# A change to a kernel

A Trainium2 kernel in raw Bass. Each change is traced through the code before it is run; then its result is given, and at the end why.

## The inputs

From the reference program:

~~~python
D_MODEL = 1024
BATCH = 1
SEQ = 512
DEPTH = 1
MEM_LEN = 256
EPS = 1e-6
SSD_INNER = 2 * D_MODEL
SSD_HEAD_DIM = 64
SSD_HEADS = SSD_INNER // SSD_HEAD_DIM
SSD_GROUPS = 4
SSD_HPG = SSD_HEADS // SSD_GROUPS
SSD_STATE = 128
SSD_CONV = 5
SSD_CHUNK = 128
SSD_XBC = SSD_INNER + 2 * SSD_GROUPS * SSD_STATE
ATTN_HEAD_DIM = 64
ATTN_Q_HEADS = D_MODEL // ATTN_HEAD_DIM
ATTN_KV_HEADS = 4
ATTN_GQA = ATTN_Q_HEADS // ATTN_KV_HEADS
ATTN_WIDTH = ATTN_Q_HEADS * ATTN_HEAD_DIM
ATTN_KV_WIDTH = ATTN_KV_HEADS * ATTN_HEAD_DIM
ATTN_WINDOW = 128
ATTN_BLOCK = 128
ROPE_THETA = 10000.0
XATTN_HEADS = 4
XATTN_HEAD_DIM = D_MODEL // XATTN_HEADS
FFN_HIDDEN = ((8 * D_MODEL + 3 * 256 - 1) // (3 * 256)) * 256
IN_SPLITS = (SSD_INNER, SSD_XBC, SSD_HEADS, SSD_HEADS, ATTN_WIDTH, ATTN_KV_WIDTH, ATTN_KV_WIDTH, 2 * D_MODEL)
IN_WIDTH = SSD_INNER + SSD_XBC + 2 * SSD_HEADS + ATTN_WIDTH + 2 * ATTN_KV_WIDTH + 2 * D_MODEL
D_MIX = D_MODEL
HGRN_W = D_MIX // 2
HGRN_HEADS = 4
def setup_inputs(seed=0):
    out = dict(first_inputs(seed))
    for name, value in second_inputs(seed + 1).items():
        if name != "x":
            out[name + "_2"] = value
    return out
def setup_inputs(seed=0):
    import zlib
    import numpy as np
    out = dict(_drawn_inputs(seed))
    spreads = {}
    factors = {'ssd_norm_g': 4.028,
     'attn_sink': 8.0,
     'norm_xattn_g': 8.0,
     'norm_mem_g': 8.0,
     'norm_ffn_g': 2.973,
     'ffn1_norm_2': 5.291,
     'mix_norm_2': 2.78,
     'lb_param_2': 8.0,
     'hgrn_out_norm_2': 8.0,
     'xattn_norm_2': 8.0,
     'mem_norm_2': 8.0,
     'ffn2_norm_2': 22.592,
     'final_norm_2': 8.077}
    for name, (base, spread) in spreads.items():
        noise = np.random.default_rng([zlib.crc32(name.encode()), seed]).standard_normal(out[name].shape)
        drawn = base * np.exp(spread * noise) if base else spread * noise
        out[name] = __import__('jax').numpy.asarray(drawn.astype(out[name].dtype))
    for name, factor in factors.items():
        out[name] = (out[name] * factor).astype(out[name].dtype)
    return out
~~~

## The kernel

This version passes the check below. Parts that the changes do not touch are left out, as marked.

~~~python
from contextlib import ExitStack
import concourse.bass as bass
from concourse import mybir
F32 = mybir.dt.float32
F32R = mybir.dt.float32r
I32 = mybir.dt.int32
ACT = mybir.ActivationFunctionType
ALU = mybir.AluOpType
AX = mybir.AxisListType
P = 128
S = 512
BASE = 17408
EPS = 1e-6
# ... lines 14 to 22 left out
class Counts:
    def __init__(self, make):
        self.make, self.sems, self.count, self.when, self.latest, self.full = make, {}, {}, {}, {}, False
    def up(self, engine, name, events, by):
        if name not in self.sems:
            self.sems[name] = self.make("s_" + name)
        self.count[name] = self.count.get(name, 0) + by
        for event in events:
            self.when[event] = (self.sems[name], self.count[name])
        if by == 1:
            self.latest[engine] = (self.sems[name], self.count[name])
        return self.sems[name], by
    def at(self, *event):
        if event not in self.when:
            assert not self.full, event
            return NONE
        return self.when[event]
    def mark(self, engine, label):
# ... lines 41 to 46 left out
    def wait_ge(self, sem, n):
        if n and self.seen.get(id(sem), 0) < n:
            self.seen[id(sem)] = n
            self.engine.wait_ge(sem, n)
# ... lines 51 to 59 left out
    def new(self, *key):
        self.use[key] = self.n
        self.n += 1
# ... lines 63 to 65 left out
def build(nc, io, scr):
    with ExitStack() as ctx:
# ... lines 68 to 72 left out
        at = T.at
# ... lines 74 to 88 left out
        acc = at_kb(114, [P, S], name="acc")
# ... lines 90 to 148 left out
        qb_, ke, kN = (at_kb(192 + 2 * i, [P, S], name="hw") for i in range(3))
        state = [None] + [at_kb(198 + 0.5 * i, [P, P], name="state") for i in range(3)]
        lvl = at_kb(199.5, [P, 7, P], name="lvl")
        osq = at_kb(203, [P, S], name="osq")
# ... lines 153 to 155 left out
        main, side = Ring(bank[0:4]), Ring(bank[4:8])
        tmp = Ring([at_kb(106 + i * 2, [P, S], name="T") for i in range(4)])
        zb = Ring([at_kb(kb, [P, S], name="zb") for kb in (139, 155)])
        W = Ring([at_kb(182 + 2 * i, [P, S], name="W") for i in range(3)])
        def V(name, i=0, n=1):
            o = VEC[name] + i
            return vec[:, o:o + n]
        def free(ring, name, n):
            return at(name, "free", n - len(ring.tiles)) if n >= len(ring.tiles) else NONE
        def v4(ap):
            return ap.rearrange("p (c t) -> p c t", c=4)
        def v8(ap):
            return ap.rearrange("p (h d) -> p h d", h=8)
        def b64(ap):
            return ap.unsqueeze(2).to_broadcast([P, 8, 64])
# ... lines 171 to 180 stand in the diff
        for i in range(2):
            weights(f"q{i}", columns("w_in", i, 5184), 8, "mix")
        weights("k", [(io["w_in"], 6208, 256)], 8, "mix")
        weights("v", [(io["w_in"], 6464, 256)], 8, "mix", nat=True)
        for i in range(4):
            weights(f"xs{i}", columns("w_in", i, 2048), 8, "mix", "pool")
        weights("C", columns("w_in", 9), 8, "mix", "pool")
        weights("B", columns("w_in", 8), 8, "mix", "pool")
        weights("dt", [(io["w_in"], 5120, 64)], 8, "mix", "pool", nat=True)
        for n, c0 in (("ga", 7744), ("gs", 6720)):
            for i in range(2):
                weights(f"{n}{i}", columns("w_in", i, c0), 8, "mix")
# ... lines 193 to 202 left out
        for i in range(2):
            weights(f"xq1{i}", columns("w_xattn_q", i), 8, "xat")
        for i in range(4):
            weights(f"mkv2{i}", columns("w_kv_mem_2", i), 8, "m2", nat=i >= 2, ntok=256)
        for i in range(2):
            weights(f"xo1{i}", columns("w_xattn_out", i), 8, "xo1")
        def ffn_weights(tag, g, gc, u, uc, down):
            for i in range(11):
                weights(f"{tag}{i}", [(io[g], gc + 256 * i, 256), (io[u], uc + 256 * i, 256)], 8, tag)
            for i in range(2):
                weights(f"{tag}d{i}", columns(down, i), 22, "h" + tag)
        ffn_weights("fa", "w_ffn_in", 0, "w_ffn_in", 2816, "w_ffn_out")
        ffn_weights("fb", "ffn1_gate_2", 0, "ffn1_up_2", 0, "ffn1_down_2")
# ... lines 216 to 222 stand in the diff
            weights(f"xo2{i}", columns("w_o_mem_2", i), 8, "xo2")
        ffn_weights("fc", "ffn2_gate_2", 0, "ffn2_up_2", 0, "ffn2_down_2")
        NS = len(slots)
        X8h, X8l = [xh[:, k, :] for k in range(8)], [xl[:, k, :] for k in range(8)]
        OPERAND = {n: (X8h, X8l) for n in ("mix", "xat", "fa", "fb", "mix2", "xat2", "fc")}
# ... lines 228 to 237 left out
        def step(kind, *args):
            ORDER.append((kind, args))
# ... lines 240 to 259 left out
        def flush():
            while jobs or aged:
                pump()
            settle()
# ... lines 264 to 274 left out
        def run_beside(points):
            point()
            for g in list(beside):
                g[2] += g[1] / points
                while g[2] >= 1 and g in beside:
                    g[2] -= 1
                    if next(g[0], "end") == "end":
                        beside.remove(g)
        def start(gen, rate):
            beside.append([gen, rate, 0.0])
            return beside[-1]
        def drain(g):
            if g in beside:
# ... lines 288 to 297 stand in the diff
                    step("mm", name, j, m)
                    if i == g["ids"][-1]:
                        evict(m)
                    if m == (g["M"] - 1) // 2:
                        pump()
                    run_beside(g["M"])
                if j == 0 and late:
                    late.pop(0)()
        def square(tag, k):
            tmp.new("sq", tag, k)
            step("square", tag, k)
        def norm(tag, lag=1):
            def first():
# ... lines 311 to 319 left out
        def residual(tag, base):
            def evict(m):
                k = base + m
                step("residual", tag, k)
                if tag != "fin":
                    step("x_split", tag, k)
                    soon(1, "x_lo", tag, k)
                square(tag, k)
                if tag == "fb":
                    square("fb2", k)
            return evict
# ... lines 331 to 357 left out
        def ev_q(base):
            def evict(m):
# ... lines 360 to 409 left out
        def ev_conv(j):
            step("conv_in", j)
            def conv():
                tmp.new("ac", j)
                step("conv", j)
                def silu():
# ... lines 416 to 418 left out
                    def turn():
# ... lines 420 to 424 left out
        def ev_gate(key, base):
            def evict(m):
# ... lines 427 to 447 left out
        def ev_ba(base):
            def evict(m):
# ... lines 450 to 527 left out
        def ev_z(g):
            def evict(m):
# ... lines 530 to 537 left out
        def memory(tag, runs):
# ... lines 539 to 549 left out
            def ev(kind, i):
                def evict(m):
# ... lines 552 to 569 left out
        for _ in range(3):
# ... lines 571 to 577 left out
        def ev_bs(base):
            def evict(m):
# ... lines 580 to 588 left out
        def cross(tag, out, filler):
# ... lines 590 to 609 left out
            first = start(heads((0, 1)), 2)
            gemm(f"xq{tag}1", lambda m: step("xq_out", tag, 4 + m))
            drain(first)
            second = start(heads((2, 3)), 2 if filler else 4)
            if filler:
                memory(2, second)
                drain(second)
# ... lines 617 to 623 left out
        def ffn(tag, out):
            if tag == "fb":
                def first():
# ... lines 627 to 631 left out
                    def both():
# ... lines 633 to 635 left out
                        def scale():
# ... lines 637 to 647 left out
            for i in range(11):
                def evict(m, i=i):
# ... lines 650 to 657 left out
            for b in range(2):
                gemm(f"{tag}d{b}", residual(out, 4 * b))
# ... lines 660 to 663 left out
        step("mark", "mixer2")
        step("bounds")
        def ev_f(m):
            step("f_out", m)
            def job():
                tmp.new("f", m)
# ... lines 670 to 676 stand in the diff
            def evict(m):
                step("h_out", kind, m)
# ... lines 679 to 689 stand in the diff
            def conv():
                tmp.new("uc", m)
                step("u_conv", m)
            jobs.append(conv)
        def ev_b(m):
            tmp.new("b", m)
            step("b_out", m)
            soon(1, "b_split", m)
# ... lines 698 to 764 stand in the diff
        settle()
        for k in (0, 3, 6):
            step("fin_gain", k)
        side.new("rms", "fin")
        tmp.new("diag", "fin")
        step("rms", "fin")
        side.new("spread", "fin")
        step("mark", "Rfin")
# ... lines 773 to 778 left out
        RNS = {tag: (Rn1, 1.0 / 1024) for tag in ("xat", "fa", "fb", "xat2", "fc", "fin")}
        RNS.update({"mix": (Rn, 1.0 / 1024), "mix2": (Rn, 1.0 / 1024), "m1": (Rmn, 1.0 / 1024), "m2": (Rmn, 1.0 / 1024),
                    "h": (small[:, 20:24], 1.0 / 128)})
        RES = {"mix": (None, None, "mix"), "xat": ("bs", None, "xat"), "fa": ("heads1", None, "ffn"),
# ... lines 783 to 787 left out
        LEVEL = (64, 32, 16, 8, 4, 2, 1)
        ON_POOL = (0, 3, 6)
        ENGINES = ("pe", "act", "dve", "pool")
        def tensor(e, w):
            def up(name, *events):
                return T.up("pe", name, events, 1)
            def mm(out, l, r, start, stop, skip=False):
                return e.matmul(out, l, r, start=start, stop=stop, skip_group_check=skip)
            def weight_tile(name, j, m):
                g = G[name]
                i, n = g["ids"][j], g["n"]
                u, b = main(name, m)
                h, l = whi[i % NH], wlo[i % NH]
                xh_, xl_ = OPERAND[g["X"]]
                out = b[:, 0:n] if g["nat"] else b[:, 0:g["ntok"]]
                last = i == g["ids"][-1]
                w.wait_ge(*at("w lo", i))
# ... lines 805 to 820 stand in the diff
                    ins.then_inc(*up("gemm", ("full", name, m), ("w used", i)))
                elif last:
                    ins.then_inc(*up("gemm", ("full", name, m)))
                elif m == g["M"] - 1:
                    ins.then_inc(*up("gemm", ("w used", i)))
            def column_sums(b, sums, width):
                for c in range(width // P):
                    ins = mm(b[:, c:c + 1], sums[:, chunk(c)], ones[:, 0:1], True, True)
                return ins
            def rms(*tag):
                u, b = side("rms", *tag)
                sums, width = SUMS[tag[0]]
                w.wait_ge(*at("cst"))
                w.wait_ge(*free(side, "side", u))
                w.wait_ge(*at("sum", *tag, 7) if tag[0] != "h" else at("h sq", tag[1]))
                column_sums(b, sums, width).then_inc(*up("rms_sum", ("rms sum", *tag)))
# ... lines 837 to 839 left out
            def spread(tag):
# ... lines 841 to 845 left out
                mm(b[:, 0:width], ones, t[:, 0:width], True, True).then_inc(
# ... lines 847 to 859 left out
            def p_turn(i, j):
# ... lines 861 to 866 left out
                ins.then_inc(*up("p_turn", ("p turn", i, j)))
# ... lines 868 to 877 left out
            def turn(j):
# ... lines 879 to 884 left out
                ins.then_inc(*up("turn", ("turn", j)))
# ... lines 886 to 901 left out
            def state_(g, i):
# ... lines 903 to 907 left out
                mm(b[:], BN[:, g, chunk(c)], xw[i % 2][:], True, True).then_inc(*up("state", ("state", g, i)))
            def decay(g, c, half):
                if half == 0:
# ... lines 911 to 914 left out
                    mm(b[:, 0:P], BT[:, g, chunk(c)], CT[:, g, chunk(c)], True, True).then_inc(
# ... lines 916 to 940 left out
            def across_(g, c):
                for d, H in ((0, HF[c]), (1, HB[c])):
# ... lines 943 to 947 left out
                    mm(b[:], CT[:, g, chunk(c)], H[:], True, True).then_inc(*up("off", ("off", g, c, d)))
            def y_turn(j):
# ... lines 950 to 955 left out
                ins.then_inc(*up("y_turn", ("y turn", j)))
# ... lines 957 to 966 left out
            def x_turn(tag, h, t):
                u, b = side("xt", tag, h, t)
                w.wait_ge(*free(side, "side", u))
                w.wait_ge(*at("x scale", tag, h))
                for qb in range(4):
                    ins = e.transpose(b[:, chunk(qb)], xp[h % 2][:, qb, chunk(t)], ident)
                ins.then_inc(*up("x_turn", ("x turn", tag, h, t)))
# ... lines 974 to 982 left out
            def diagonal(h):
# ... lines 984 to 989 left out
                ins.then_inc(*up("level", ("diagonal", h)))
            def select(h, li):
                u, b = side("lv", h, li)
                n, t = W(h, li)
                w.wait_ge(*free(side, "side", u))
                w.wait_ge(*at("level k", h, li))
                w.wait_ge(*at("level q", h, li))
                for c in range(4):
                    ins = mm(b[:, chunk(c)], t[:, chunk(c)], t[:, chunk(c)], True, True)
                ins.then_inc(*up("level", ("level", h, li), ("W", "free", n)))
            def ke_turn(h):
                u, b = side("ke", h)
                w.wait_ge(*free(side, "side", u))
                w.wait_ge(*at("ke", h))
                for c in range(3):
                    ins = e.transpose(b[:, chunk(c)], ke[:, chunk(c)], ident)
                ins.then_inc(*up("h_tail", ("ke turn", h)))
            def h_states(h):
# ... lines 1008 to 1011 left out
                for c in range(3):
                    ins = mm(b[:, chunk(c)], kN[:, chunk(c)], vi[:, c, chunk(h)], True, True)
                ins.then_inc(*up("h_tail", ("h states", h)))
            def h_read(h):
                u, o = side("ho", h)
# ... lines 1017 to 1019 left out
                w.wait_ge(*at("qb", h))
                for c in range(4):
                    ins = mm(o[:, chunk(c)], vi[:, c, chunk(h)], SC[h % 2][:, c, :], True, c == 0)
# ... lines 1023 to 1029 stand in the diff
                mm(b[:], ones, osq[:], True, True).then_inc(*up("h_tail", ("h spread", h)))
            does = {"mm": weight_tile, "rms": rms, "two_rms": two_rms, "spread": spread, "scores": scores, "p_turn": p_turn,
# ... lines 1032 to 1038 stand in the diff
                elif kind in does:
                    does[kind](*args)
        def scalar(e, w):
            def up(name, *events):
                return T.up("act", name, events, 1)
            def copy(out, in_, scale=None):
                if scale is None:
                    return e.activation(out, in_, ACT.Copy)
                return e.activation(out, in_, ACT.Copy, scale=scale)
            def first():
                w.wait_ge(*at("vec"))
                copy(nsink[:], V("sink", 0, 16), -1.0).then_inc(*up("nsink", ("nsink",)))
            def weight(i):
                pieces, k, lo = slots[i]
# ... lines 1053 to 1056 left out
                copy(whi[i % NH][:, :, 0:n], raw[i % NR][:, :, 0:n]).then_inc(*up("w_hi", ("w hi", i)))
            def x_split(tag, k):
                label, scale, gain = RES[tag]
# ... lines 1060 to 1068 left out
                copy(xh[:, k, :], xT[:, k, :], g).then_inc(*up("x_hi", ("x hi", tag, k)))
            def square(tag, k):
# ... lines 1071 to 1083 left out
                e.activation(t[:, 0:wide], src, ACT.Square, scale=gain).then_inc(*up("square", ("square", tag, k)))
            def rms(*tag):
                rn, scale = RNS[tag[0]]
                w.wait_ge(*at("rms mean", *tag))
                e.activation(rn, rn, ACT.Sqrt).then_inc(*up("rms_sqrt", ("rms sqrt", *tag)))
            def two_rms():
                rms("fb")
                w.wait_ge(*at("rms2 mean"))
                e.activation(Rn2, Rn2, ACT.Sqrt).then_inc(*up("rms_sqrt", ("rms2 sqrt",)))
            def spread(tag):
# ... lines 1094 to 1104 left out
                copy(out[:, 0:width], b[:, 0:width]).then_inc(*up("R", ("R", tag), ("side", "free", u)))
            def q_out(k):
                u, b = main(f"q{k // 4}", k % 4)
                w.wait_ge(*at("full", f"q{k // 4}", k % 4))
                copy(q[:, k, :], b[:]).then_inc(*up("q_out", ("q out", k), ("main", "free", u)))
            def k_out(m):
                u, b = main("k", m)
                w.wait_ge(*at("full", "k", m))
                copy(kr[:, m, :], b[:]).then_inc(*up("q_out", ("q out", 8 + m), ("main", "free", u)))
            def v_out(m):
                u, b = main("v", m)
                w.wait_ge(*at("full", "v", m))
                w.wait_ge(*at("rn", "mix"))
                copy(v[:, m, :], b[:, 0:256], Rn[:, m:m + 1]).then_inc(*up("v_out", ("v out", m), ("main", "free", u)))
# ... lines 1119 to 1127 left out
            def p_turn(i, j):
# ... lines 1129 to 1131 left out
                w.wait_ge(*at("p turn", i, j))
                if i:
                    w.wait_ge(*at("pv", i - 1))
                copy(pt[j][:], b[:]).then_inc(*up("o_out", ("pt", i, j), ("side", "free", u)))
# ... lines 1136 to 1152 left out
            def turn(j):
# ... lines 1154 to 1249 left out
            def y_scale(g):
                w.wait_ge(*at("y mean", g))
                e.activation(ss[:, 4 * g:4 * g + 4], ss[:, 4 * g:4 * g + 4], ACT.Sqrt).then_inc(*up("y_act", ("y sqrt", g)))
            def y_turn(j):
# ... lines 1254 to 1257 left out
                w.wait_ge(*at("y turn", j))
                copy(yh[j][:], b[:], V("gssd", j)).then_inc(*up("branch_hi", ("y hi", j)))
            def bs_out(k):
                n, t = tmp("bs", k)
                w.wait_ge(*at("y turn", 15))
                w.wait_ge(*at("bs sum", k))
                copy(gh[:, k, :], t[:]).then_inc(*up("branch_hi", ("g hi", k)))
            def m_split(tag, k):
                w.wait_ge(*at("pe", f"mem{tag}"))
                w.wait_ge(*at("m in", f"m{tag}", k))
                copy(mh[:, k, :], mt[:, k, :], V("mem" if tag == 1 else "mem_2", k)).then_inc(
                    *up("m_hi", ("m hi", tag, k)))
            def mv_out(tag, i, m):
# ... lines 1271 to 1273 left out
                w.wait_ge(*at("rn", f"m{tag}"))
                w.wait_ge(*at("full", f"mkv{tag}{2 + i}", m))
                copy(t[:], b[:], Rmn[:, m:m + 1]).then_inc(*up("mv_out", ("mv out", tag, i, m), ("main", "free", u)))
            def x_scores(tag, h, half):
# ... lines 1278 to 1280 left out
                for t in range(2):
                    qb = 2 * half + t
                    ins = e.activation(xp[h % 2][:, qb, :], b[:, t * 256:t * 256 + 256], ACT.Exp, bias=s[:, 1, qb:qb + 1],
                                       scale=0.0625, accum_out=s[:, 2, qb:qb + 1])
                ins.then_inc(*up("x_exp", ("x exp", tag, h, half), ("side", "free", u)))
            def x_turn(tag, h, t):
                u, b = side("xt", tag, h, t)
                w.wait_ge(*at("x turn", tag, h, t))
# ... lines 1289 to 1292 left out
                copy(xpt[2 * (h % 2) + t][:], b[:]).then_inc(*up("xpt", ("xpt", tag, h, t), ("side", "free", u)))
            def x_pv(tag, h, dv):
                u, b = side("xo", tag, h, dv)
                w.wait_ge(*at("x pv", tag, h, dv))
                copy(xoh[:, 2 * h + dv, :], b[:]).then_inc(*up("xo_hi", ("xo hi", tag, 2 * h + dv)))
# ... lines 1298 to 1301 left out
            def ffn_up(tag, j):
# ... lines 1303 to 1306 left out
                copy(hh[j][:], t[:]).then_inc(*up("h_hi", ("h hi", tag, j)))
# ... lines 1308 to 1315 left out
            def f_log(m):
# ... lines 1317 to 1319 left out
            def h_silu(kind, m):
# ... lines 1321 to 1324 left out
                e.activation(t[:], dst[:, m, :], ACT.Tanh, scale=0.5 / c).then_inc(*up("mixer2_act", ("h tanh", kind, m)))
            def i_out(m):
# ... lines 1327 to 1329 left out
                w.wait_ge(*at("rn", "mix2"))
                w.wait_ge(*at("full", "hi", m))
                copy(vi[:, m, :], b[:], Rn[:, m:m + 1]).then_inc(*up("v_in", ("v in", m), ("main", "free", u)))
            def b_split(m):
                n, t = tmp("b", m)
                w.wait_ge(*at("b conv", m))
                copy(wh[4 + m][:], t[:]).then_inc(*up("branch_hi", ("w2 hi", 4 + m)))
            def level(h, li):
                n, t = W(h, li)
                w.wait_ge(*at("level in", h, li))
                e.activation(t[:], t[:], ACT.Exp).then_inc(*up("level_exp", ("level exp", h, li)))
            def ends(h):
                last = v4(bb[:, h, :])
                w.wait_ge(*at("ke in", h))
                e.activation(ke[:], ke[:], ACT.Exp).then_inc(*up("head_act", ("ke exp", h)))
                if h:
                    w.wait_ge(*at("h read", h - 1))
                    w.wait_ge(*at("h state", h - 1, 3))
                e.activation(qb_[:], bb[:, h, :], ACT.Exp).then_inc(*up("head_act", ("qb exp", h)))
                e.activation(dec[:], last[:, :, 127], ACT.Exp).then_inc(*up("head_act", ("dec", h)))
            def ke_turn(h):
# ... lines 1351 to 1366 stand in the diff
                w.wait_ge(*at("h gated", h))
                copy(wh[h][:], osq[:]).then_inc(*up("branch_hi", ("w2 hi", h)))
            def fin_gain(k):
                w.wait_ge(*at("res", "fin", k))
                copy(xT[:, k, :], xT[:, k, :], V("fin_2", k)).then_inc(*up("fin_gain", ("fin gain", k)))
            does = {"vec": first, "constants": identity, "w": weight, "x_split": x_split, "square": square, "rms": rms,
                    "two_rms": two_rms, "spread": spread, "q_out": q_out, "k_out": k_out, "v_out": v_out,
                    "softmax": softmax, "p_turn": p_turn, "pv": pv, "silu": silu, "turn": turn, "gate": gate,
# ... lines 1375 to 1385 left out
        def vector(e, w):
            def up(name, *events):
                return T.up("dve", name, events, 1)
            def tt(out, a, b, op):
                return e.tensor_tensor(out, a, b, op)
            def ts(out, a, s1, s2, op0, op1=None):
                if op1 is None:
                    return e.tensor_scalar(out, a, s1, None, op0)
                return e.tensor_scalar(out, a, s1, s2, op0, op1)
            def stt(out, a, s, b, op0, op1):
                return e.scalar_tensor_tensor(out, a, s, b, op0, op1)
            def first():
                w.wait_ge(*at("vec"))
                tt(gboth[:], V("fin", 0, 8), V("ffn1_2", 0, 8), ALU.mult).then_inc(*up("bounds", ("gboth",)))
            def weight(i):
                pieces, k, lo = slots[i]
# ... lines 1402 to 1407 left out
            def x_lo(tag, k):
# ... lines 1409 to 1411 left out
                stt(xl[:, k, :], xT[:, k, :], g, xh[:, k, :].bitcast(F32), ALU.mult, ALU.subtract).then_inc(
                    *up("x_lo", ("x lo", tag, k)))
            def square(tag, k):
# ... lines 1415 to 1419 left out
                w.wait_ge(*at("sum", tag, k - 1))
                tt(sums[:, 0:width], sums[:, 0:width], t[:, 0:width], ALU.add).then_inc(
                    *up("sum", ("sum", tag, k), ("tmp", "free", n)))
            def mean(*tag):
                u, b = side("rms", *tag)
                rn, scale = RNS[tag[0]]
                n = SUMS[tag[0]][1] // P
                w.wait_ge(*at("rms sum", *tag))
                ts(rn, b[:, 0:n], scale, EPS, ALU.mult, ALU.add).then_inc(
                    *up("norm", ("rms mean", *tag), ("side", "free", u)))
                w.wait_ge(*at("rms sqrt", *tag))
                e.reciprocal(rn, rn).then_inc(*up("norm", ("rn", *tag)))
            def diagonals(tag, rn):
                n, t = tmp("diag", tag)
                w.wait_ge(*free(tmp, "tmp", n))
                w.wait_ge(*at("rn", tag))
# ... lines 1436 to 1439 left out
            def rms(tag):
                mean(tag)
                diagonals(tag, RNS[tag][0])
            def two_rms():
                mean("fb")
                u, b = side("rms", "fb2")
                w.wait_ge(*at("rn", "fb"))
                w.wait_ge(*at("rms sum", "fb2"))
                stt(Rn2, b[:, 0:4], 1.0 / 1024, Rn1, ALU.mult, ALU.mult).then_inc(
# ... lines 1449 to 1452 left out
                ts(Rn2, Rn2, EPS, None, ALU.add).then_inc(*up("norm", ("rms2 mean",)))
                w.wait_ge(*at("rms2 sqrt"))
                e.reciprocal(Rn3, Rn2).then_inc(*up("norm", ("rn2", 2)))
                w.wait_ge(*at("rn2", 2))
                tt(Rn3, Rn3, Rn1, ALU.mult).then_inc(*up("norm", ("rn", "fb2")))
# ... lines 1458 to 1779 left out
            def residual(tag, k):
                scale = RES[tag][1]
                name = f"{SUM_OF[tag]}{k // 4}"
                u, b = main(name, k % 4)
                x = xT[:, k, :]
                w.wait_ge(*at("full", name, k % 4))
                if tag == "xat":
                    w.wait_ge(*at("x again", k))
                elif tag == "mix2":
                    w.wait_ge(*at("x scaled"))
                else:
                    w.wait_ge(*at("res", BEFORE[tag], k))
                if scale is None:
                    ins = tt(x, x, b[:], ALU.add)
                else:
                    ins = stt(x, b[:], scale, x, ALU.mult, ALU.add)
                ins.then_inc(*up("res", ("res", tag, k), ("main", "free", u)))
            def bounds():
# ... lines 1798 to 1805 left out
                tt(lbt[:, 3, :], lbt[:, 1, :], lbt[:, 2, :], ALU.add).then_inc(*up("bounds", ("lb sum",)))
                w.wait_ge(*at("lb sum"))
                e.reciprocal(lbt[:, 4, :], lbt[:, 3, :]).then_inc(*up("bounds", ("lb inverse",)))
# ... lines 1809 to 1811 left out
                ts(lbt[:, 6, :], lbt[:, 5, :], -1.0, 1.0, ALU.mult, ALU.add).then_inc(*up("bounds", ("lb",)))
# ... lines 1813 to 1817 left out
            def f_gate(m):
# ... lines 1819 to 1821 left out
                ts(t[:], t[:], oml[:, m:m + 1], lb_[:, m:m + 1], ALU.mult, ALU.add).then_inc(*up("f_gate", ("f", m)))
                w.wait_ge(*at("f", m))
                ts(kk_[:, m, :], t[:], -1.0, 1.0, ALU.mult, ALU.add).then_inc(*up("f_gate", ("f gate", m)))
            def f_log(m):
# ... lines 1826 to 1830 left out
            def h_out(kind, m):
# ... lines 1832 to 1835 left out
                stt(dst[:, m, :], b[:], c, R[:], ALU.mult, ALU.mult).then_inc(
                    *up("mixer2_in", ("h out", kind, m), ("main", "free", u)))
            def h_silu(kind, m):
# ... lines 1839 to 1841 left out
                stt(dst, t[:], 1.0, dst, ALU.add, ALU.mult).then_inc(
# ... lines 1843 to 1857 left out
            def u_conv(m):
# ... lines 1859 to 1863 left out
                ts(t[:], u, k2, None, ALU.mult).then_inc(*up("u_conv", ("u conv", m, 0)))
                w.wait_ge(*at("u conv", m, 0))
                stt(t[:, 1:S], u[:, 0:S - 1], k1, t[:, 1:S], ALU.mult, ALU.add).then_inc(*up("u_conv", ("u conv", m, 1)))
                w.wait_ge(*at("u conv", m, 1))
                stt(t[:, 2:S], u[:, 0:S - 2], k0, t[:, 2:S], ALU.mult, ALU.add).then_inc(*up("u_conv", ("u conv", m, 2)))
# ... lines 1869 to 1874 left out
            def b_lo(m):
                n, t = tmp("b", m)
                w.wait_ge(*at("w2 hi", 4 + m))
                tt(wl[4 + m][:], t[:], wh[4 + m][:].bitcast(F32), ALU.subtract).then_inc(
                    *up("branch_lo", ("x lo", "w2", 4 + m), ("tmp", "free", n)))
            def diagonal(h):
                u, b = side("dg", h)
                if h >= 2:
                    w.wait_ge(*at("h read", h - 2))
                w.wait_ge(*at("cst"))
                w.wait_ge(*at("diagonal", h))
                tt(SC[h % 2][:], v4(b[:]), ident.unsqueeze(1).to_broadcast([P, 4, P]), ALU.mult).then_inc(
                    *up("selected", ("selected", h, -1), ("side", "free", u)))
            def halves(ap, L):
                v = ap.rearrange("p (n x) -> p n x", x=2 * L)
                return v[:, :, 0:L], v[:, :, L:2 * L]
            def level(h, li):
                L = LEVEL[li]
                n, t = W(h, li)
                b = bb[:, h, :].rearrange("p (n x) -> p n x", x=2 * L)
                ref = b[:, :, L - 1:L].to_broadcast([P, S // (2 * L), L])
                b0, b1 = halves(bb[:, h, :], L)
                t0, t1 = halves(t[:], L)
                w.wait_ge(*free(W, "W", n))
# ... lines 1899 to 1908 stand in the diff
                w.wait_ge(*at("selected", h, li - 1))
                e.copy_predicated(SC[h % 2][:], lvl[:, li, :].bitcast(I32).unsqueeze(1).to_broadcast([P, 4, P]),
                                  v4(b[:])).then_inc(*up("selected", ("selected", h, li), ("side", "free", u)))
# ... lines 1912 to 1918 stand in the diff
            def h_states(h):
                u, b = side("hst", h)
                w.wait_ge(*at("h states", h))
                w.wait_ge(*at("dec", h))
                if h:
                    w.wait_ge(*at("h read", h - 1))
                e.tensor_copy(state[1][:], b[:, 0:P]).then_inc(*up("head", ("h state", h, 1)))
                for c in (1, 2):
                    w.wait_ge(*at("h state", h, c))
                    ins = stt(state[c + 1][:], state[c][:], dec[:, c:c + 1], b[:, chunk(c)], ALU.mult, ALU.add)
                    if c == 1:
                        ins.then_inc(*up("head", ("h state", h, 2)))
# ... lines 1931 to 1938 stand in the diff
                ins.then_inc(*up("head", ("h diag", h)))
            def h_norm(h):
# ... lines 1941 to 1947 stand in the diff
                tt(wl[h][:], osq[:], wh[h][:].bitcast(F32), ALU.subtract).then_inc(
                    *up("branch_lo", ("x lo", "w2", h), ("w2 lo", h)))
            def out(k):
# ... lines 1951 to 1954 left out
                stt(xT[:, k, :], xT[:, k, :], V("fin_2", k), R[:], ALU.mult, ALU.mult).then_inc(*up("out", ("out", k)))
            does = {"vec": first, "w": weight, "x_lo": x_lo, "square": square, "rms": rms, "two_rms": two_rms,
# ... lines 1957 to 1960 left out
                    "decayed": decayed, "within": within_, "across": across_, "z_out": z_out, "z_gate": z_gate,
                    "y_scale": y_scale, "y_turn": y_turn, "bs_out": bs_out, "bs_lo": bs_lo, "m_split": m_split,
                    "mk_out": mk_out, "xq_out": xq_out, "x_scores": x_scores, "x_scale": x_scale, "x_pv": x_pv,
# ... lines 1964 to 1971 stand in the diff
                elif kind in does:
                    does[kind](*args)
        def gpsimd(e, w):
            def up(name, *events):
                return T.up("pool", name, events, 1)
            def tt(out, a, b, op):
                return e.tensor_tensor(out, a, b, op)
            def weight(i):
                pieces, k, lo = slots[i]
                if lo != "pool":
# ... lines 1982 to 1986 left out
            def square(tag, k):
                n, t = tmp("sq", tag, k)
# ... lines 1989 to 1992 left out
                if k:
                    w.wait_ge(*at("sum", tag, k - 1))
                    tt(sums[:, 0:width], sums[:, 0:width], t[:, 0:width], ALU.add).then_inc(
                        *up("sum_pool", ("sum", tag, k), ("tmp", "free", n)))
                    return
                label = {"m1": "mem1", "m2": "mem2", "mix": None, "fb2": "fad"}.get(tag) or RES.get(tag, [None])[0]
# ... lines 1999 to 2004 stand in the diff
                t = qs[i % 4]
                w.wait_ge(*at("half in", i))
                w.wait_ge(*at("sin"))
# ... lines 2008 to 2031 left out
            def dt_x(g, c):
                n = 4 * g + c
                w.wait_ge(*at("dt"))
                w.wait_ge(*at("aT lo"))
# ... lines 2036 to 2041 left out
            def within_(g, c, half):
# ... lines 2043 to 2046 left out
                tt(v8(x), v8(x), b64(V("dskip", 8 * g, 8)), ALU.mult).then_inc(*up("scan_pool", ("skip", g, c)))
# ... lines 2048 to 2068 left out
                w.wait_ge(*at("u conv", m, 2))
                e.tensor_copy(cu[:, m, :], t[:]).then_inc(*up("conv2_pool", ("u there", m), ("tmp", "free", n)))
            def b_out(m):
                n, t = tmp("b", m)
# ... lines 2073 to 2079 stand in the diff
                k0 = kk_[:, h, :].rearrange("p (n x) -> p n x", x=2 * L)[:, :, 0:L]
                w.wait_ge(*at("f gate", h))
                w.wait_ge(*at("level exp", h, li))
                tt(t0, t0, k0, ALU.mult).then_inc(*up("level_k", ("level k", h, li)))
            def ends(h):
                w.wait_ge(*at("f gate", h))
                w.wait_ge(*at("ke exp", h))
                tt(ke[:], ke[:], kk_[:, h, :], ALU.mult).then_inc(*up("head_pool", ("ke", h)))
# ... lines 2088 to 2090 left out
            def h_gate(h):
                w.wait_ge(*at("h normed", h))
                w.wait_ge(*at("h silu", "g", h))
                tt(osq[:], osq[:], sg[:, h, :], ALU.mult).then_inc(*up("head_pool", ("h gated", h)))
            def out(k):
                if k not in ON_POOL:
                    return
                w.wait_ge(*at("R", "fin"))
                w.wait_ge(*at("fin gain", k))
# ... lines 2100 to 2106 stand in the diff
                elif kind in does:
                    does[kind](*args)
        def sync(e, w):
            def up(name, *events):
                return T.up("sp", "d_" + name, events, 16)
            def vectors():
                e.dma_start(vec[:], io["vecs"]).then_inc(*up("vec", ("vec",)))
            def load(i):
                pieces, k, lo = slots[i]
                if i >= NR:
                    w.wait_ge(*at("w hi", i - NR))
                    w.wait_ge(*at("w lo", i - NR))
# ... lines 2119 to 2152 left out
            def ga_load(k):
                w.wait_ge(*at("gate there", "ga", k))
                w.wait_ge(*at("x lo", "o", k))
# ... lines 2156 to 2175 left out
            def x_again():
                w.wait_ge(*at("y turn", 15))
# ... lines 2178 to 2188 left out
            def m_load(tag, k):
                w.wait_ge(*at("w used", G["z3" if tag == 1 else "xq11"]["ids"][1]))
# ... lines 2191 to 2241 left out
        def _(e):
            sync(e, Waits(e))
        @block.scalar
        def _(e):
            scalar(e, Waits(e))
        @block.vector
        def _(e):
            vector(e, Waits(e))
        @block.gpsimd
        def _(e):
            gpsimd(e, Waits(e))
        @block.tensor
        def _(e):
# ... lines 2255 to 2262 left out
def constants():
# ... lines 2264 to 2274 left out
    lv = []
    for L in (64, 32, 16, 8, 4, 2, 1):
# ... lines 2277 to 2318 left out
~~~

## The check

Each version is built for the chip and then run in the instruction-level simulator with its race detector on. The run must end, and the outputs must be finite and agree with the reference within bounds. A version can fail by a data race, a semaphore race, a deadlock, NaN or inf, wrong values, a read of memory that it has not written, or a refusal by the build. The simulator fills memory that was never written with NaN and refuses most reads of bytes that still belong to an earlier tile.

## Change 1, to the kernel above

~~~diff
--- before.py
+++ after.py
@@ -171,10 +171,10 @@
         def chunk(c):
             return slice(c * P, (c + 1) * P)
         slots, G = [], {}
-        def weights(name, pieces, nk, X, lo="dve", nat=False, ntok=S):
+        def weights(name, pieces, nk, X, lo="dve", nat=False, ntok=S, order=None):
             n = sum(p[2] for p in pieces)
             ids = list(range(len(slots), len(slots) + nk // 2))
-            slots.extend((pieces, k, lo) for k in range(0, nk, 2))
+            slots.extend((pieces, k, lo) for k in order or range(0, nk, 2))
             G[name] = dict(ids=ids, n=n, X=X, nat=nat, ntok=ntok, M=ntok // P if nat else n // P)
         def columns(w, i, c0=0):
             return [(io[w], c0 + 512 * i, 512)]
@@ -216,7 +216,7 @@
         for n, i in (("hf", 1), ("hq", 0), ("hi", 2), ("hg", 3), ("hc", 5), ("hu", 6), ("hb", 4)):
             weights(n, columns("w_in_2", i), 8, "mix2", "dve" if n == "hf" else "pool", nat=n == "hi")
         for i in range(2):
-            weights(f"ho{i}", columns("w_out_2", i), 8, "w2")
+            weights(f"ho{i}", columns("w_out_2", i), 8, "w2", order=(0, 4, 6, 2))
         for i in range(2):
             weights(f"xq2{i}", columns("w_q_mem_2", i), 8, "xat2")
         for i in range(2):
@@ -288,10 +288,12 @@
                 for _ in g[0]:
                     point()
                 beside.remove(g)
-        def gemm(name, evict):
+        def gemm(name, evict, last=None):
             g = G[name]
             for j, i in enumerate(g["ids"]):
                 split_to(i + 3)
+                if last and i == g["ids"][-1]:
+                    drain(last)
                 for m in range(g["M"]):
                     if j == 0:
                         main.new(name, m)
@@ -670,7 +672,10 @@
                 step("f_sig", m)
                 def second():
                     step("f_gate", m)
-                    return lambda: step("f_log", m)
+                    def third():
+                        step("f_log", m)
+                        f_there.add(m)
+                    return third
                 return second
             jobs.append(job)
         def ev_silu(kind):
@@ -679,11 +684,10 @@
                 def job():
                     tmp.new("hs", kind, m)
                     step("h_silu", kind, m)
-                    if kind == "g":
-                        g_there.add(m)
+                    (g_there if kind == "g" else q_there).add(m)
                 jobs.append(job)
             return evict
-        g_there = set()
+        f_there, q_there, g_there = set(), set(), set()
         def ev_u(m):
             tmp.new("u", m)
             step("u_out", m)
@@ -698,67 +702,63 @@
             soon(2, "b_lo", m)
         LEVELS = (64, 32, 16, 8, 4, 2, 1)
         def recur():
-            def finish(h):
-                side.new("ke", h)
-                step("ke_turn", h)
-                yield
-                side.new("hst", h)
-                step("h_states", h)
-                yield
-                side.new("ho", h)
-                step("h_read", h)
-                yield
-                side.new("rms", "h", h)
-                step("h_rms", h)
-                yield
-                side.new("hsp", h)
-                step("h_norm", h)
-                while h not in g_there:
-                    yield
-                step("h_gate", h)
-                yield
             seq = [(h, li) for h in range(4) for li in range(7)]
-            tail = None
-            for n in range(len(seq) + 2):
+            for n in range(len(seq) + 8):
                 if n < len(seq):
                     h, li = seq[n]
+                    while li == 0 and not (h in f_there and h in q_there):
+                        yield
                     if li == 0:
                         side.new("dg", h)
                         step("diagonal", h)
                     W.new(h, li)
                     step("level", h, li)
-                if n >= 2:
-                    h, li = seq[n - 2]
-                    side.new("lv", h, li)
-                    step("select", h, li)
-                    if tail and li < 5:
-                        if next(tail, "end") == "end":
-                            tail = None
-                    if li == 5 and tail:
-                        for _ in tail:
-                            yield
-                        tail = None
-                    if li == 5:
-                        step("ends", h)
-                    if li == 6:
-                        tail = finish(h)
-                yield
-            for _ in tail:
+                if 3 <= n < len(seq) + 3:
+                    step("choose", *seq[n - 3])
+                if 1 <= n <= len(seq):
+                    step("level_mul", *seq[n - 1])
+                if 2 <= n <= len(seq) + 1:
+                    side.new("lv", *seq[n - 2])
+                    step("select", *seq[n - 2])
+                h, li = n // 7, n % 7
+                if li == 3 and h < 4:
+                    step("ends", h)
+                if li == 5 and h < 4:
+                    side.new("ke", h)
+                    step("ke_turn", h)
+                if li == 6 and h < 4:
+                    side.new("hst", h)
+                    step("h_states", h)
+                h -= 1
+                if h >= 0 and li == 2:
+                    side.new("ho", h)
+                    step("h_read", h)
+                if h >= 0 and li == 3:
+                    side.new("rms", "h", h)
+                    step("h_rms", h)
+                if h >= 0 and li == 4:
+                    step("h_diag", h)
+                if h >= 0 and li == 5:
+                    side.new("hsp", h)
+                    step("h_spread", h)
+                if h >= 0 and li == 6:
+                    step("h_norm", h)
+                if n >= 7 and li == 0 and n > 7:
+                    while n // 7 - 2 not in g_there:
+                        yield
+                    step("h_gate", n // 7 - 2)
                 yield
         gemm("hf", ev_f)
         gemm("hq", ev_silu("q"))
+        rec = start(recur(), 1.75)
         gemm("hi", lambda m: step("i_out", m))
-        flush()
-        rec = start(recur(), 3)
         gemm("hg", ev_silu("g"))
         gemm("hc", lambda m: step("c_out", m))
-        flush()
         gemm("hu", ev_u)
         gemm("hb", ev_b)
-        drain(rec)
+        step("mark", "rec")
+        gemm("ho0", residual("xat2", 0), last=rec)
         settle()
-        step("mark", "rec")
-        gemm("ho0", residual("xat2", 0))
         gemm("ho1", residual("xat2", 4))
         cross(2, "fc", False)
         ffn("fc", "fin")
@@ -805,16 +805,17 @@
                 if j == 0:
                     w.wait_ge(*free(main, "main", u))
                 for kk in range(2):
-                    k = 2 * j + kk
+                    k = slots[i][1] + kk
+                    first = j == 0 and kk == 0
                     w.wait_ge(*at("x lo", g["X"], k))
                     if g["nat"]:
                         a, c = xh_[k][:, chunk(m)], xl_[k][:, chunk(m)]
-                        mm(out, a, h[:, kk, 0:n], k == 0, False)
+                        mm(out, a, h[:, kk, 0:n], first, False)
                         mm(out, a, l[:, kk, 0:n], False, False)
                         ins = mm(out, c, h[:, kk, 0:n], False, last and kk == 1)
                     else:
                         a, c = h[:, kk, chunk(m)], l[:, kk, chunk(m)]
-                        mm(out, a, xh_[k], k == 0, False)
+                        mm(out, a, xh_[k], first, False)
                         mm(out, a, xl_[k], False, False)
                         ins = mm(out, c, xh_[k], False, last and kk == 1)
                 if last and m == g["M"] - 1:
@@ -1023,7 +1024,7 @@
                     if c:
                         ins = mm(o[:, chunk(c)], state[c][:], qb_[:, chunk(c)], False, True)
                 ins.then_inc(*up("h_tail", ("h read", h)))
-            def h_norm(h):
+            def h_spread(h):
                 u, b = side("hsp", h)
                 w.wait_ge(*free(side, "side", u))
                 w.wait_ge(*at("h diag", h))
@@ -1032,7 +1033,7 @@
                     "pv": pv, "turn": turn, "cum": cum, "state": state_, "decay": decay, "within": within_,
                     "across": across_, "y_turn": y_turn, "x_scores": x_scores, "x_turn": x_turn, "x_pv": x_pv,
                     "diagonal": diagonal, "select": select, "ke_turn": ke_turn, "h_states": h_states,
-                    "h_read": h_read, "h_rms": lambda h: rms("h", h), "h_norm": h_norm}
+                    "h_read": h_read, "h_rms": lambda h: rms("h", h), "h_spread": h_spread}
             for kind, args in ORDER:
                 if kind == "mark":
                     T.mark("pe", args[0])
@@ -1351,16 +1352,18 @@
                 u, b = side("ke", h)
                 w.wait_ge(*at("ke turn", h))
                 if h:
-                    w.wait_ge(*at("h read", h - 1))
+                    w.wait_ge(*at("h states", h - 1))
                 copy(kN[:, 0:384], b[:, 0:384]).then_inc(*up("head_act", ("kN", h), ("side", "free", u)))
             def h_read(h):
                 u, b = side("ho", h)
                 w.wait_ge(*at("h read", h))
-                copy(ke[:], b[:]).then_inc(*up("head_act", ("h o", h), ("side", "free", u)))
+                if h:
+                    w.wait_ge(*at("h normed", h - 1))
+                copy(acc[:], b[:]).then_inc(*up("head_act", ("h o", h), ("side", "free", u)))
                 w.wait_ge(*at("h o", h))
                 if h:
                     w.wait_ge(*at("w2 lo", h - 1))
-                e.activation(osq[:], ke[:], ACT.Square).then_inc(*up("head_act", ("h sq", h)))
+                e.activation(osq[:], acc[:], ACT.Square).then_inc(*up("head_act", ("h sq", h)))
             def h_gate(h):
                 w.wait_ge(*at("selected", h, 6))
                 w.wait_ge(*at("h read", h))
@@ -1899,10 +1902,14 @@
                 w.wait_ge(*at("f scan", h))
                 tt(t1, b1, ref, ALU.subtract)
                 tt(t0, ref, b0, ALU.subtract).then_inc(*up("level_dve", ("level in", h, li)))
+            def level_mul(h, li):
+                L = LEVEL[li]
+                n, t = W(h, li)
+                t1 = halves(t[:], L)[1]
                 w.wait_ge(*at("h silu", "q", h))
                 w.wait_ge(*at("level exp", h, li))
                 tt(t1, t1, halves(hq_[:, h, :], L)[1], ALU.mult).then_inc(*up("level_dve", ("level q", h, li)))
-            def select(h, li):
+            def choose(h, li):
                 u, b = side("lv", h, li)
                 w.wait_ge(*at("lvl in"))
                 w.wait_ge(*at("level", h, li))
@@ -1912,7 +1919,7 @@
             def ends(h):
                 last = v4(bb[:, h, :])
                 if h:
-                    w.wait_ge(*at("h normed", h - 1))
+                    w.wait_ge(*at("ke turn", h - 1))
                 w.wait_ge(*at("f scan", h))
                 tt(v4(ke[:]), last[:, :, 127:128].to_broadcast([P, 4, P]), last, ALU.subtract).then_inc(
                     *up("head", ("ke in", h)))
@@ -1931,8 +1938,15 @@
                     else:
                         ins.then_inc(*up("head", ("h state", h, 3), ("side", "free", u)))
             def h_rms(h):
-                mean("h", h)
+                u, b = side("rms", "h", h)
+                rn, scale = RNS["h"]
+                w.wait_ge(*at("rms sum", "h", h))
+                ts(rn, b[:, 0:4], scale, EPS, ALU.mult, ALU.add).then_inc(
+                    *up("head", ("rms mean", "h", h), ("side", "free", u)))
+            def h_diag(h):
                 rn = RNS["h"][0]
+                w.wait_ge(*at("rms sqrt", "h", h))
+                e.reciprocal(rn, rn).then_inc(*up("head", ("rn", "h", h)))
                 w.wait_ge(*at("rn", "h", h))
                 for c in range(4):
                     ins = ts(osq[:, chunk(c)], ident, rn[:, c:c + 1], None, ALU.mult)
@@ -1941,7 +1955,7 @@
                 u, b = side("hsp", h)
                 w.wait_ge(*at("h o", h))
                 w.wait_ge(*at("h spread", h))
-                stt(osq[:], ke[:], V("hn", h), b[:], ALU.mult, ALU.mult).then_inc(
+                stt(osq[:], acc[:], V("hn", h), b[:], ALU.mult, ALU.mult).then_inc(
                     *up("head", ("h normed", h), ("side", "free", u)))
             def h_gate(h):
                 w.wait_ge(*at("w2 hi", h))
@@ -1964,8 +1978,8 @@
                     "ffn_gate": ffn_gate, "ffn_up": ffn_up, "h_lo": h_lo, "x_scaled": x_scaled, "residual": residual,
                     "bounds": bounds, "f_out": f_out, "f_gate": f_gate, "f_log": f_log, "h_out": h_out,
                     "h_silu": h_silu, "c_out": c_out, "u_out": u_out, "u_conv": u_conv, "b_out": b_out, "b_lo": b_lo,
-                    "diagonal": diagonal, "level": level, "select": select, "ends": ends, "h_states": h_states,
-                    "h_rms": h_rms, "h_norm": h_norm, "h_gate": h_gate, "out": out}
+                    "diagonal": diagonal, "level": level, "level_mul": level_mul, "choose": choose, "ends": ends, "h_states": h_states,
+                    "h_rms": h_rms, "h_diag": h_diag, "h_norm": h_norm, "h_gate": h_gate, "out": out}
             for kind, args in ORDER:
                 if kind == "mark":
                     T.mark("dve", args[0])
@@ -1999,6 +2013,8 @@
                 if label:
                     for other in ("pe", "dve", "act"):
                         w.wait_ge(*at(other, label))
+                if tag == "xat2":
+                    w.wait_ge(*at("h normed", 3))
                 e.tensor_copy(sums[:, 0:width], t[:, 0:width]).then_inc(
                     *up("sum_pool", ("sum", tag, k), ("tmp", "free", n)))
             def rotate(i):
@@ -2073,7 +2089,7 @@
                 w.wait_ge(*at("u there", m))
                 w.wait_ge(*at("b in", m))
                 tt(t[:], t[:], cu[:, m, :], ALU.mult).then_inc(*up("conv2_pool", ("b conv", m)))
-            def level(h, li):
+            def level_mul(h, li):
                 L = LEVEL[li]
                 n, t = W(h, li)
                 t0 = t[:].rearrange("p (n x) -> p n x", x=2 * L)[:, :, 0:L]
@@ -2100,7 +2116,7 @@
                 tt(xT[:, k, :], xT[:, k, :], R[:], ALU.mult).then_inc(*up("out_pool", ("out", k)))
             does = {"w": weight, "square": square, "rotate": rotate, "weigh": weigh, "state": state_, "dt_x": dt_x,
                     "within": within_, "across": across_, "ffn_gate": ffn_gate, "u_conv": u_conv, "b_out": b_out,
-                    "level": level, "ends": ends, "h_gate": h_gate, "out": out}
+                    "level_mul": level_mul, "ends": ends, "h_gate": h_gate, "out": out}
             for kind, args in ORDER:
                 if kind == "mark":
                     T.mark("pool", args[0])
~~~

### Trace

1. Hunks in order.
- `weights(..., order=None)`: the k sequence of `slots`; `ho0`, `ho1` get (0, 4, 6, 2).
- `gemm(..., last=None)`: drains a generator before the final slot.
- `third`, `f_there`, `q_there`: build-time flags.
- `recur`: one loop of 36 trips; `level` split into `level` and `level_mul`, and the DVE's `select` made a step of its own, `choose`; head tail pipelined. It uses rings `side` (4 banks) and `W` (3 tiles).
- Start moved before `hi`, rate 1.75; two `flush()` gone; mark "rec" moved before `ho0`, settle after it.
- PE `weight_tile`: k from `slots[i][1]`, start flag from `first`. PE `h_norm` renamed `h_spread`.
- ACT: `kN` waits on "h states"; the head output goes to `acc`, with a wait on "h normed" h-1.
- DVE: `level_mul`, `choose`, `ends` waiting on "ke turn", `h_rms`/`h_diag` split, `h_norm` reading `acc`.
- Pool: wait on "h normed" 3 for tag xat2; `level` renamed.

2. Weight order. Does the operand follow the weight? `ho0` ids give k = 0,1 / 4,5 / 6,7 / 2,3, and `k = slots[i][1] + kk` picks xh_[k] likewise. For an ordinary gemm `slots[i][1]` is 2j, so nothing changes. `first = j == 0 and kk == 0` is true once per bank, on its first matmul; the stop flag is on `last and kk == 1`. The PSUM page wants the first matmul of a group to clear the bits, and it does. Each later slot accumulates into the same `main` bank.

3. Generator counts. `g[2] += g[1] / points` runs 4 slots × M times: 7 advances per gemm. hi, hg, hc, hu, hb give 35; slots 0 to 2 of `ho0` give 5 more. The loop has n = 0..35. Events for `ho0` slot 0 are "x lo" w2 0 and 1: `h_gate` 0 is at n = 14, `h_gate` 1 at n = 21. Both steps enter ORDER far before the 35th advance unless the flags stall the loop for over ten advances. Heads 2 and 3 are at n = 28 and 35, and `drain(last)` places them before slot (2,3).

4. Can the flags stall that long? `pump` is left out. One pump per slot is printed. With one job per pump: f0 in hf; f1, f2, f3, q0 in hq; q1..q3 in hi; g0 in hg; g1..g3 in hc; u0 in hu; u1..u3 in the first three slots of hb, so `u_conv` precedes `b_out` on the Pool queue. If aged continuations share pumps differently, the tally could move; the body is unseen.

5. Is `vi` written before the PE reads it? `h_states` 0 is at n = 6, the seventh advance at the earliest. 0.4375 × 16 = 7 exactly, reached at slot 3, m = 3 of hi, and `evict(m)` precedes `run_beside`. So `i_out` 0..3 are earlier in ORDER, and no cycle forms. `h_read` 0 at n = 9 is later still.

6. Trips by hand. n = 0: diagonal, level(0,0). n = 1: level(0,1), level_mul(0,0). n = 2: level(0,2), level_mul(0,1), select(0,0). n = 3: level(0,3), choose(0,0), level_mul(0,2), select(0,1), ends 0. Level(0,3) reuses the `W` slot of (0,0), whose free event is select(0,0), placed at n = 2. Middle, n = 16: choose(1,6), select(2,0), h_read 1; "selected" (1,6) is placed before the read. Last: n = 30 choose(3,6) and h_read 3; 31 rms; 32 diag; 33 spread; 34 norm; 35 gate, with 35 // 7 - 2 = 3. All four heads finish.

7. `side` ring, distance 4. Steady sequence by n % 7: 0 dg, lv; 1 lv; 2 lv, ho; 3 lv, rms; 4 lv; 5 lv, ke, hsp; 6 lv, hst. dg follows ke by four, freed by the ACT at trip 5. The next lv follows hsp, freed by `h_norm` at trip 6. lv of trip 1 follows lv of 6, freed by choose at 0. At trip 2, lv follows hst and ho follows dg, both read already. lv of 3 and rms follow the lvs of 0 and 1; lv of 4 follows lv of 2; lv of 5 follows ho; ke follows lv of 3; hsp follows rms. At 6, lv follows lv of 4, and hst follows lv of 5, freed by choose of the same trip, which stands earlier. No wait points forward, and no two engines share a live bank.

8. `ke`, `kN`, `qb_`, `dec`, `state`. `ends` h writes `ke` after "ke turn" h-1, the final read now that the output lives in `acc`. `kN` is read only by the `h_states` matmuls, and "h states" h-1 covers them. ACT `ends` h at 7h+3 waits for "h read" h-1 (trip 7h+2) and "h state" h-1,3, covering `qb_` and `dec`. DVE `h_states` h waits for "h read" h-1 before rewriting `state`.

9. `SC[h % 2]`: choose of head h-1 overlaps diagonal h, which uses the other buffer; head h-2 is guarded by "h read" h-2.

10. `osq`, `rn`, `acc`. The ACT writes `acc` after "h normed" h-1, the last reader. Square writes `osq` after "w2 lo" h-1. The PE sums it; `h_rms` waits "rms sum"; `h_diag` waits "rms sqrt" before the reciprocal and "rn" after it, as the Vector page's warning on same-engine read-after-write requires. Its overwrite of `osq` therefore follows the PE read. `h_spread` waits "h diag"; `h_norm` waits "h spread".

11. `acc` neighbours. It covers 114 to 116 KiB and `tmp` ends at 114. Lines 90 to 148 are left out, so other tenants of those bytes cannot be excluded from print.

12. Mark "rec" now precedes heads still running. Who relies on it? RES for xat2 is unseen. Later work hangs on "full" ho0: `residual` waits for it, and the final slot waits for "x lo" w2 2 and 3, whose chain closes the last head on every engine. x_split, x_lo and square follow `residual`; the Pool write of the sum also waits for "h normed" 3. So the mark's weakness is covered for that path.

13. Drain against weight prefetch. `split_to(i + 3)` precedes `drain(last)`. A weight step that waited for "w used" i would block the ACT while the PE awaits the drained heads. NH is unseen, but the old code already ran recurrence steps between the m tiles of slot i, with ACT work behind the same prefetch; waiting on i would have stopped it there too. "w used" i-1 needs k = 6,7, whose `b_split` and `b_lo` come by `soon` one or two points after hb, ahead of slot (6,7).

14. Names and legality. "choose" and "h_diag" are DVE only, "h_spread" PE only, and "level_mul" is in both the DVE and Pool tables; ACT keeps "level". The Pool multiplies touch only SBUF. ACT writes SBUF `acc` from PSUM.

15. Weighing: the loop, rings and guards close on the printed lines. The riskiest new access is the ACT write of `acc`, closed by `w.wait_ge(*at("h normed", h - 1))` and, at the far end, by the Pool wait on "h normed" 3. What remains is the unseen layout and the unseen `pump`. The forecast is a pass.

Verdict before the run: it passes the check (chance of passing: 80 in 100).

### Result

The version passed the check. It also gave the right result on a Trainium2 chip.

## Why change 1 passed

A near version failed with a data race:

~~~text
RaceCondition: Single-core race (core 0)
READ(osq221_269) without proper synchronization with prior op WRITE(osq221_269) which is Pool instruction #316, but this READ is only synchronized with Pool instructions through #313.
Prior Instruction I-9842 :  PL TensorTensor wait:S[s_h_silu]>=8 out=[dt.float32@osq221_269_set:[[512, 128], [1, 512]]] in=[dt.float32@osq221_269_set:[[512, 128], [1, 512]], dt.float32@sg194_242_set+1536:[[2048, 128], [1, 512]]] op=AluOpType.mult  update:S[s_head_pool]++1
[cut]
~~~

From that version to this one:

~~~diff
--- before.py
+++ after.py
@@ -749,5 +749,4 @@
                     step("h_gate", n // 7 - 2)
                 yield
-            step("h_gate", 3)
         gemm("hf", ev_f)
         gemm("hq", ev_silu("q"))
~~~

The easiest place to break is the end of the pipelined loop, where each head must be gated once. `for n in range(len(seq) + 8)` runs n = 0 to 35, and `step("h_gate", n // 7 - 2)` fires at n = 14, 21, 28 and 35, for heads 0, 1, 2 and 3. The last trip already covers head 3.

The near version adds `step("h_gate", 3)` after the loop. Pool then runs `tt(osq[:], osq[:], sg[:, h, :], ALU.mult)` twice for head 3. Both take the same waits, on "h normed" and "h silu". `Waits` omits a wait already seen, so the second multiply gets no new one, and nothing waits for the first to complete. The message shows the first write with `wait:S[s_h_silu]>=8`. Its unsynchronized reader is not printed; it is likely the second Pool multiply, ordered with Pool only through #313.

The rule applied is the message's: a read needs synchronization with the prior write. Even if ordered, the duplicate would multiply by the gate twice (not run). In the passing version one gate multiply follows `w.wait_ge(*at("h normed", h))`, and the ACT copy to `wh[h]` waits on "h gated".

The trace in hindsight. Step 6 decides it: `35 // 7 - 2 = 3`, so "All four heads finish", and step 3 places the other gates at n = 14, 21 and 28. The trace never asked whether a head could be gated twice, nor did it look at Pool reading and writing `osq` in place, which is the risk the near version shows. Steps 7 to 10 recount correctly. Steps 4 and 13 rested on the unseen `pump` and NH, step 11 on the unseen neighbours of `acc`, and step 12 on the unseen RES entry. The passing run settles those doubts for the simulator, and the reported correct result adds a run on the chip.

To carry over. When a drained tail is folded into a pipelined loop, count how often each stage fires per head up to the last trip. A leftover in-place step can repeat waits already met and so have nothing that orders it after the first.
